# A change to a kernel

A Trainium2 kernel in raw Bass for eight cores. Each change is traced through the code before it is run; then its result is given, and at the end why.

## The inputs

From the reference program:

~~~python
D_MODEL = 2048
BATCH = 4
SEQ = 2048
DEPTH = 1
D_MIX = D_MODEL
ATTN_WIDTH = D_MIX // 2
GMLP_WIDTH = D_MIX - ATTN_WIDTH
ATTN_HEAD_DIM = 128
N_ATTN_HEADS = ATTN_WIDTH // ATTN_HEAD_DIM
DIFF_HALF = ATTN_HEAD_DIM // 2
ROPE_DIM = DIFF_HALF // 4
ROPE_THETA = 500000.0
N_GMLP_HEADS = 8
GMLP_HEAD_DIM = GMLP_WIDTH // N_GMLP_HEADS
CHUNK = 128
Q_BLOCK = 128
QK_WIDTH = N_ATTN_HEADS * 2 * DIFF_HALF
IN_WIDTH = 2 * QK_WIDTH + ATTN_WIDTH + 2 * GMLP_WIDTH
D_FF = 5632
CONV_WIDTH = 3
PLE_DIM = 256
EPS = 1e-6
kernel_name = "hybrid_diffattn_gmlp_convffn_encoder"
def setup_inputs(seed: int = 0) -> dict:
    key = jax.random.key(seed)
    ks = jax.random.split(key, 24)
    f32 = jnp.float32
    nrm = lambda k, shape, s: jax.random.normal(k, shape, f32) * s
    gain = lambda k, shape: 1.0 + 0.05 * jax.random.normal(k, shape, f32)
    L = DEPTH
    x = jax.random.normal(ks[0], (BATCH, SEQ, D_MODEL), f32)
    p = jax.random.normal(ks[1], (DEPTH, BATCH, SEQ, PLE_DIM), f32)
    positions = jnp.broadcast_to(jnp.arange(SEQ, dtype=jnp.int32), (BATCH, SEQ))
    return {
        "x": x,
        "p": p,
        "positions": positions,
        "g_mix": gain(ks[2], (L, D_MODEL)),
        "w_in": nrm(ks[3], (L, D_MODEL, IN_WIDTH), D_MODEL ** -0.5),
        "lambda_q1": nrm(ks[4], (L, DIFF_HALF), 0.1),
        "lambda_k1": nrm(ks[5], (L, DIFF_HALF), 0.1),
        "lambda_q2": nrm(ks[6], (L, DIFF_HALF), 0.1),
        "lambda_k2": nrm(ks[7], (L, DIFF_HALF), 0.1),
        "g_subln": gain(ks[8], (L, ATTN_HEAD_DIM)),
        "gmlp_ln_g": gain(ks[9], (L, GMLP_WIDTH)),
        "gmlp_ln_b": nrm(ks[10], (L, GMLP_WIDTH), 0.02),
        "w_spatial": nrm(ks[11], (L, N_GMLP_HEADS, CHUNK, CHUNK), CHUNK ** -0.5),
        "b_spatial": gain(ks[12], (L, N_GMLP_HEADS, CHUNK)),
        "w_out": nrm(ks[13], (L, D_MIX, D_MODEL), D_MIX ** -0.5),
        "g_ffn": gain(ks[14], (L, D_MODEL)),
        "w_up": nrm(ks[15], (L, D_MODEL, 2 * D_FF), D_MODEL ** -0.5),
        "conv_w": nrm(ks[16], (L, CONV_WIDTH, 2 * D_FF), CONV_WIDTH ** -0.5),
        "conv_b": nrm(ks[17], (L, 2 * D_FF), 0.02),
        "w_down": nrm(ks[18], (L, D_FF, D_MODEL), D_FF ** -0.5),
        "g_ple": gain(ks[19], (L, D_MODEL)),
        "w_ple_gate": nrm(ks[20], (L, D_MODEL, D_MODEL), D_MODEL ** -0.5),
        "w_ple_up": nrm(ks[21], (L, PLE_DIM, D_MODEL), PLE_DIM ** -0.5),
        "g_final": gain(ks[22], (D_MODEL,)),
    }
~~~

## The kernel

This version passes the check below. Parts that the changes do not touch are left out, as marked.

~~~python
import itertools
import math
from contextlib import ExitStack
import numpy as np
import concourse.bass as bass
import concourse.mybir as mybir
from concourse.bass_utils import run_bass_kernel_spmd
F32 = mybir.dt.float32
BF16 = mybir.dt.bfloat16
I32 = mybir.dt.int32
AF = mybir.ActivationFunctionType
ALU = mybir.AluOpType
# ... lines 13 to 19 left out
NB = 342
BLK = ((0, 342), (342, 342), (684, 342))
NT = 1026
# ... lines 23 to 27 left out
    def mark(self, key=None, by=1):
        self.n += by
        if key is not None:
            assert key not in self.value, key
            self.value[key] = self.n
        return self.sem, by
    def at(self, key):
        return self.sem, 1 if self.known is None else self.known[key]
# ... lines 36 to 38 left out
def build(known):
# ... lines 40 to 69 left out
    with ExitStack() as es:
        big = es.enter_context(nc.sbuf_tensor("big", [128, TOTAL], F32))
        ps = es.enter_context(nc.psum_tensor("ps", [128, 8, 512], F32))
        sigs = {}
        def sig(name):
            s = Sig(es.enter_context(nc.semaphore(name)), None if known is None else known["sig"][name])
            sigs[name] = s
            return s
# ... lines 78 to 109 left out
        ZR = carve(4128)
        ZRO = carve(4128)
        ZS = carve(3 * 2080)
# ... lines 113 to 128 left out
        xga = V(Z1, BF16, 16, 1152)
# ... lines 130 to 132 left out
        qT = V(Z4, BF16, 8, 1040)
        mixA = qT
# ... lines 135 to 141 left out
        rown = V(ZR, F32, 1032)
        roth = V(ZRO, F32, 1024)
        KS = [V(ZS + i * 2080, BF16, 1040) for i in range(3)]
        KB = [V(ZS + i * 1040, BF16, 512) for i in range(6)]
# ... lines 146 to 195 left out
        WK, WV, WKR, WQ, WO, WFF = 0, 6, 14, 28, 40, 88
# ... lines 197 to 203 left out
        for g, (p0, n) in enumerate(GROUPS):
# ... lines 205 to 207 left out
            stages.append(("down", g))
        WUP, WDN = {}, {}
        for kind, p in stages:
            if kind == "up":
                WUP[p] = len(wsrc)
                wsrc += [wup_d[p], wup_d[44 + p]]
            else:
                WDN[p] = len(wsrc)
                p0, n = GROUPS[p]
                wsrc += [wdn_d[j, :, p0:p0 + n, :] for j in range(16)]
        WG = len(wsrc)
        wsrc += [wg_d[t] for t in range(16)]
        NWT = len(wsrc)
        MID = (0, 6, 1, 2, 7, 3, 4, 8, 5, 0, 9, 6, 1, 10, 2, 7, 11, 3, 4, 12, 8, 5, 0, 9, 6)
        def wslot(n):
            if n < 60:
                return n % 6
            if n < 85:
                return MID[n - 60]
            return (n - 84) % 6 if n < WG + 6 else n - WG
        WOFF = [ZW + i * 4096 for i in range(6)] + [Z3 + i * 4096 for i in range(8)] + [Z4 + 20480 + i * 4096 for i in range(2)]
        def wt(n, a=16, b=128):
            return V(WOFF[wslot(n)], BF16, a, b)
        w_in = [sig("weight_slot%d" % i) for i in range(16)]
        w_done = {}
        x_in = [sig("x_slot%d" % i) for i in range(8)]
        c_in = {n: sig("const_" + n) for n in ("gcols", "invf", "lamv", "gsub", "lncols", "cw", "wsT", "bias", "pT", "wpu", "sel", "planes")}
# ... lines 235 to 240 stand in the diff
        y_tail = [sig("y_last_stored%d" % i) for i in range(2)]
        pe_k = sig("pe_keys_and_norms")
        pe_v = sig("pe_values")
        pe_g = sig("pe_gating_and_queries")
        pe_s = sig("pe_scores")
        pe_o = sig("pe_attention_sums")
        pe_w = sig("pe_output_projection")
        pe_u = sig("pe_up")
        pe_d = sig("pe_down")
        pe_p = sig("pe_gate")
        a_x = sig("act_x")
        a_t = sig("act_tables")
        a_g = sig("act_gating")
        a_e = sig("act_exp")
        a_n = sig("act_attention_norms")
        a_h = sig("act_residual")
        a_f = sig("act_ffn")
        a_p = sig("act_gate")
        d_c = sig("dve_constants")
        d_x = sig("dve_x_and_keys")
        d_t = sig("dve_tables")
        d_g = sig("dve_gating_and_queries")
        d_n = sig("dve_attention")
        d_m = sig("dve_mixing")
        d_h = sig("dve_residual")
        d_f = sig("dve_ffn")
        d_p = sig("dve_gate")
        p_x = sig("pool_x")
        p_f = sig("pool_ffn")
        p_g = sig("pool_gate")
        def used(n, s, key):
            w_done[n] = (s, key)
        XB = ((xgb, 0, roth, 8), (xgb, 1, roth, 12), (xga, 0, rown, 0), (xga, 1, rown, 4))
        x_src = [xo_d[bk, i] for bk in range(2) for i in range(8)] + [xa_d[bk, i] for bk in range(2) for i in range(8)]
        x_src += [xh_d[i] for i in range(2)]
        MORE = {0: (0, 1, 2, 3), 2: (4,), 3: (5,), 4: (6,), 5: (7,)}
# ... lines 277 to 291 stand in the diff
        LAG = 4
        def behind(s):
            u, hs = s // 32, s % 32
            if hs == 4 and u >= 2:
                return [("sub", u - 2)]
            if hs in (14, 15) and u >= 1:
                return [("row", u - 1, hs - 14)]
            return []
        ring = [i for s in range(NSTEP) for i in [("e", s)] + behind(s)]
        ring += [("sub", 22), ("row", 23, 0), ("row", 23, 1), ("sub", 23)]
        ring_bank = {item: i % 4 for i, item in enumerate(ring)}
        ring_before = {item: ring[i - 4] for i, item in enumerate(ring) if i >= 4}
        assert ring_bank["sub", 22] == 0
        SPATIAL = {24: 0, 8 * 32 + 8: 15}
        SPATIAL.update({32 * u + 8 + 16 * i: 2 * u - 1 + i for u in range(1, 8) for i in range(2)})
        SPATIAL_HALO = 8 * 32 + 20
        FILL = (0, 0, 0, 1, 1, 1, 2, 1, 1, 1, 2, 1, 1, 1, 2, 1)
        proj = [(b, j, n) for b in range(2) for j in range(16) for n in range(16)]
        fills = {}
        at_ = 0
        for s_ in range(9 * 32 + 6, NSTEP + 3):
            n = FILL[(s_ - 3) % 16]
            fills[s_] = proj[at_:at_ + n]
            at_ += n
        assert at_ % 16 == 0 and at_ + 32 == len(proj), at_
        rest = [proj[at_:at_ + 16], proj[at_ + 16:at_ + 32]]
        flush = {}
# ... lines 319 to 336 left out
        def tensor_program(pe):
            def mm(out, lhsT, rhs, start, stop):
                return pe.matmul(out, lhsT=lhsT, rhs=rhs, start=start, stop=stop)
            def weight(n):
                pe.wait_ge(*w_in[wslot(n)].at(n))
            def key_tile(t, blk, b):
# ... lines 343 to 346 left out
                for kc in range(16):
                    if t == 2 and kc % 2 == 0:
                        pe.wait_ge(*a_x.at(("copy", blk, kc // 2)))
                    elif t == 2:
                        pe.wait_ge(*p_x.at(8 * blk + kc // 2))
                    m = mm(ps[:, b, :], wt(w)[:, kc, :], xg[:, kc, c0:c0 + 512], kc == 0, kc == 15)
                m.then_inc(*pe_k.mark(("k", t, blk)))
                if blk == 3:
                    used(w, pe_k, ("k", t, blk))
            def norm_sums(key, acc, n, tiles, b):
                mm(ps[:, b, 0:n], onesf, acc[:, 0:n], True, True).then_inc(*pe_k.mark(("row", key)))
                for t in range(tiles):
                    m = mm(ps[:, b + 1, t:t + 1], acc[:, t * 128:(t + 1) * 128], onesf[:, 0:1], True, True)
# ... lines 360 to 382 left out
            def value_mm(n, b, kc, half):
                i = n % 16
                xg, t = (xgb, i) if i < 8 else (xga, i - 8)
                return mm(ps[:, b, :], xg[:, kc, t * 128:(t + 1) * 128], wt(WV + 4 * half + kc // 4, 4, 512)[:, kc % 4, :], kc == 0, kc == 15)
# ... lines 387 to 391 left out
            for n in range(12):
                b = value_bank(n)
                for kc in range(16):
                    if n == 0 and kc % 4 == 0:
                        weight(WV + kc // 4)
                    m = value_mm(n, b, kc, 0)
                m.then_inc(*pe_v.mark(("v", n)))
                value_side(n)
            for sx in range(4):
                for n in range(12, 16):
                    if sx == 0:
                        value_bank(n)
                    for kc in range(4 * sx, 4 * sx + 4):
                        m = value_mm(n, VBANK[n % 6], kc, 0)
                    if sx == 3:
                        m.then_inc(*pe_v.mark(("v", n)))
                        value_side(n)
                    elif n == 15:
                        m.then_inc(*pe_v.mark(("slice", sx)))
                used(WV + sx, pe_v, ("slice", sx) if sx < 3 else ("v", 15))
            for n in range(16, 32):
                b = value_bank(n)
                for kc in range(16):
                    if n == 16 and kc % 4 == 0:
                        weight(WV + 4 + kc // 4)
                    m = value_mm(n, b, kc, 1)
                m.then_inc(*pe_v.mark(("v", n)))
                value_side(n)
            for sx in range(4):
                used(WV + 4 + sx, pe_v, ("v", 31))
            for blk in range(4):
                for t in range(2):
                    b = 2 * (blk % 3) + t
                    if blk == 3:
                        pe.wait_ge(*d_x.at(("cos", 0)))
                    elif b < 4:
                        pe.wait_ge(*a_x.at(("v", vbank_before(32, b))))
# ... lines 429 to 448 stand in the diff
                    n = 9 * half + t
                    b = 6 + n % 2
                    if n < 2:
                        pe.wait_ge(*a_x.at(("v", vbank_before(32, b))))
                    else:
                        pe.wait_ge(*a_g.at(("v", n - 2)))
                    for kc in range(16):
                        if t == 0 and kc % 4 == 0:
                            weight(w + kc // 4)
# ... lines 458 to 464 stand in the diff
                                *pe_g.mark(("wsum", i)))
                for sx in range(4):
                    used(w + sx, pe_g, ("v", 9 * half + 8))
            for t in range(4):
                gate_rows(t)
# ... lines 470 to 476 stand in the diff
                    pe.wait_ge(*d_g.at("rot_s"))
                elif t == 3:
# ... lines 479 to 490 stand in the diff
                    pe.wait_ge(*a_n.at(("ln",) + before[1:]))
                else:
                    pe.wait_ge(*a_n.at(("rm_ln", before[1])))
            def scores(s):
                (b, hh), kt, c = units[s // 32], s % 32 // 2, s % 2
                if s % 32 == 0:
                    pe.wait_ge(*d_n.at(("qz", s // 32)))
                if s == 0:
                    for i in range(6):
                        pe.wait_ge(*kb_out[i].at("all"))
                ring_free(("e", s))
                mm(ps[:, ring_bank["e", s], 0:NB], kT[:, hh, kt * 128:(kt + 1) * 128], qz[s // 32 % 2][:, c, :], True, True).then_inc(*pe_s.mark(s))
            def weighted(s):
                (b, hh), kt, c, u = units[s // 32], s % 32 // 2, s % 2, s // 32
                pe.wait_ge(*a_e.at(s))
# ... lines 506 to 512 stand in the diff
            def row_sums(u, half):
                if half == 0:
                    if u:
                        pe.wait_ge(*d_n.at(("s3", u - 1)))
                    else:
                        pe.wait_ge(*a_g.at(("v", 16)))
                for w in range(16):
                    g = w % 4
                    m = mm(ps[32 * g:32 * g + 32, 6, 0:NB], onesb[:, 0:32], Pb[(16 * u + 8 * half + w // 2) % NP][:, w % 2, :],
                           half == 0 and w < 4, half == 1 and w >= 12)
                m.then_inc(*pe_o.mark(("sum", 2 * u + half)))
            bank7 = [(a_g, ("v", 17))]
            def spatial(n):
                grp, hh = n // 8, n % 8
                pe.wait_ge(*bank7[0][0].at(bank7[0][1]))
                if n == 0:
                    pe.wait_ge(*d_g.at(("vn", 8)))
                for i in range(4):
                    m = mm(ps[:, 7, i * 128:(i + 1) * 128], gel[:, 4 * grp + i, hh * 128:(hh + 1) * 128], wsTb[:, hh, :], True, True)
                m.then_inc(*pe_o.mark(("sp", n)))
                bank7[0] = (d_m, ("sp", n))
            def spatial_halo():
                pe.wait_ge(*bank7[0][0].at(bank7[0][1]))
                for hh in range(8):
                    m = mm(ps[:, 7, 2 * hh:2 * hh + 2], gel[:, 8, hh * 128:(hh + 1) * 128], wsTb[:, hh, 0:2], True, True)
                m.then_inc(*pe_o.mark("sp_halo"))
                bank7[0] = (d_m, "sp_halo")
            def sub_norm(u):
                ring_free(("sub", u))
                pe.wait_ge(*d_n.at(("sq3", u)))
                for n in range(3):
                    m = mm(ps[:, ring_bank["sub", u], 0:NB], onesb, SP3[n], n == 0, n == 2)
                m.then_inc(*pe_o.mark(("sub", u)))
            def row_sum(u, c):
# ... lines 547 to 550 left out
                mm(ps[:, ring_bank["row", u, c], 0:NB], selw[:, c, :], RP[2], True, True).then_inc(*pe_o.mark(("row", u, c)))
            def project(b, j, n):
                kc = (n + 8) % 16
# ... lines 554 to 562 left out
                if j == 0 and n >= 8:
                    pe.wait_ge(*d_n.at(("out", 8 * b + kc)))
                src = mixA if kc < 8 else mixG
                m = mm(ps[:, bk, 0:NB], wt(w)[:, kc, :], src[:, kc % 8, b * NB:(b + 1) * NB], n == 0, n == 15)
                if n == 15:
                    m.then_inc(*pe_w.mark((b, j)))
                    used(w, pe_w, (b, j))
                    if bk == 7:
                        bank7[0] = (d_h, (b, j))
            for s in range(NSTEP + LAG):
# ... lines 573 to 592 left out
                for item in behind(s):
                    if item[0] == "sub":
                        sub_norm(item[1])
                    else:
                        row_sum(item[1], item[2])
            def last_tile(m_, n0, n1):
# ... lines 599 to 614 left out
                for n in range(n0, n1):
                    kc = (n + 8) % 16
# ... lines 617 to 620 left out
                    src = mixA if kc < 8 else mixG
                    m = mm(ps[:, bk, 0:NB], wt(w)[:, kc, :], src[:, kc % 8, 2 * NB:NT], n == 0, n == 15)
                if n1 == 16:
                    m.then_inc(*pe_w.mark((2, m_)))
                    used(w, pe_w, (2, m_))
# ... lines 626 to 641 left out
            def up_tile(f, w):
                weight(w)
                bs = TB[f % 2]
# ... lines 645 to 651 left out
                for bi, (x0, n) in enumerate(BLK):
                    for i, kc in enumerate(OJ):
                        if f == 0 and bi == 0:
                            if kc in (13, 14):
                                pe.wait_ge(*d_h.at(("hg", kc)))
                            pe.wait_ge(*a_h.at(("hg", kc)))
                        m = mm(ps[:, bs[bi], 0:n], wt(w)[:, kc, :], hg[:, kc, x0:x0 + n], i == 0, i == 15)
                m.then_inc(*pe_u.mark(f))
                used(w, pe_u, f)
                if f == 0:
                    for b in range(3):
# ... lines 663 to 667 left out
                        mm(ps[:, 6 + b % 2, 0:NB], onesf, acc, True, True).then_inc(*pe_u.mark(("ss", b)))
            f = 0
            dn = 0
            for kind, p in stages:
# ... lines 672 to 677 left out
                else:
                    p0, n = GROUPS[p]
                    for j in range(16):
# ... lines 681 to 690 left out
                        for i in range(n - held):
                            if j == 0:
                                pe.wait_ge(*d_f.at(("act", p0 + i)))
                            for bk in range(2):
                                m = mm(ps[:, bs[bk], :], wt(w, n, 128)[:, i, :], actb[(p0 + i) % 31][:, bk * 512:(bk + 1) * 512], i == 0, i == n - 1)
                        if held and j == 1:
                            pe.wait_ge(*d_f.at(("act", p0 + n - 1)))
                            for d in (dn - 1, dn):
                                for bk in range(2):
                                    m = mm(ps[:, DB[d % 4][bk], :], wt(WDN[p] + d - dn + 1, n, 128)[:, n - 1, :],
                                           actb[(p0 + n - 1) % 31][:, bk * 512:(bk + 1) * 512], False, True)
                                m.then_inc(*pe_d.mark(d))
                                used(WDN[p] + d - dn + 1, pe_d, d)
                        elif not held:
                            m.then_inc(*pe_d.mark(dn))
                            used(w, pe_d, dn)
                        dn += 1
            def norm_sum(bk, again, b):
                c0, n = GB[bk]
                mm(ps[:, b, 0:n], onesf, hac3[:, c0:c0 + n], True, True).then_inc(*pe_p.mark(("ss", bk, again)))
            for bk, (c0, n) in enumerate(GB):
                for j in range(16):
# ... lines 713 to 726 left out
                    for kc in range(16):
                        if g == 0:
                            pe.wait_ge(*a_f.at(("xp", kc)))
                        m = mm(ps[:, ga, 0:n], wt(WG + j)[:, kc, :], xp[:, kc, c0:c0 + n], kc == 0, kc == 15)
# ... lines 731 to 747 left out
                    for kc in range(2):
                        m = mm(ps[:, pb, 0:n], wpu[:, kc, j * 128:(j + 1) * 128], pTb[:, kc, c0:c0 + n], kc == 0, kc == 1)
# ... lines 750 to 753 left out
            mm(ps[:, 0, 0:n], onesf, hac3[:, c0:c0 + n], True, False)
            pe.wait_ge(*a_p.at(("sq", 46)))
            mm(ps[:, 0, 0:n], onesf, sqc[0][:, 0:n], False, False)
            pe.wait_ge(*a_p.at(("sq", 47)))
            mm(ps[:, 0, 0:n], onesf, sqc[1][:, 0:n], False, True).then_inc(*pe_p.mark("last"))
        def scalar_program(ac):
# ... lines 760 to 779 left out
            def norm(key, dst, n, tile, tiles):
                ac.wait_ge(*d_x.at(("row", key)))
                act(dst, dst, AF.Ln).then_inc(*a_x.mark(("row_ln", key)))
                ac.wait_ge(*a_x.at(("row_ln", key)))
                act(dst, dst, AF.Exp, scale=-0.5).then_inc(*a_x.mark(("row", key)))
# ... lines 785 to 806 left out
            def value_side(n):
                for what, which in side_steps(n):
# ... lines 809 to 812 left out
                    elif what == "norm":
                        norm("halo", rown[:, 1024:1026], 2, 16, 1)
# ... lines 815 to 828 left out
                act(Vt[:, T, half * 512:(half + 1) * 512], ps[:, VBANK[n % 6], :], AF.Copy, scale=rtok[:, T:T + 1]).then_inc(
                    *a_x.mark(("v", n)))
                value_side(n)
            def gate_values(half):
                for t in range(9):
                    n = 9 * half + t
                    T = t if t < 8 else 16
                    ac.wait_ge(*pe_g.at(("v", n)))
                    if n == 8:
                        ac.wait_ge(*a_x.at(("col", "halo")))
                    act(gel[:, t, half * 512:(half + 1) * 512], ps[:, 6 + n % 2, :], AF.Gelu, scale=rtok[:, T:T + 1]).then_inc(
                        *a_g.mark(("v", n)))
            def gate_rows(t):
                ac.wait_ge(*d_g.at(("u", t)))
                act(uT[:, t, 0:NT], ut[t % 2][:, 0:NT], AF.Gelu).then_inc(*a_g.mark(("u", t)))
            for t in range(4):
                gate_rows(t)
            gate_values(0)
            for t in range(4, 8):
                gate_rows(t)
            ac.wait_ge(*d_g.at(("rot", 2, 1)))
            for c in range(2):
                dst, src = placed(qT, KS[1], 56, c, 0, NT)
                ac.dma_start(out=dst, in_=src).then_inc(*ks_out[1].mark(("q", 1) if c else None, 16))
            gate_values(1)
            def gate_rstd():
                ac.wait_ge(*d_g.at("mr"))
# ... lines 856 to 867 stand in the diff
                act(LA, LA, AF.Exp, scale=-1.0).then_inc(*a_n.mark(("inv", u)))
            def sub_log(u):
                if u == 0:
                    ac.wait_ge(*d_c.at("ones"))
                ac.wait_ge(*pe_o.at(("sub", u)))
                act(RM, ps[:, ring_bank["sub", u], 0:NB], AF.Ln, scale=1.0 / 128, bias=epsc).then_inc(*a_n.mark(("rm_ln", u)))
            def sub_rstd(u):
                ac.wait_ge(*a_n.at(("rm_ln", u)))
                act(RM, RM, AF.Exp, scale=-0.5).then_inc(*a_n.mark(("rm", u)))
            hsq_last = [None]
            def square(b, j):
                hd = h[:, j, b * NB:(b + 1) * NB]
                ac.wait_ge(*d_h.at((b, j)))
                if j == 0:
                    act(hacc[:, b * NB:(b + 1) * NB], hd, AF.Square).then_inc(*a_h.mark(("sq", b, j)))
                else:
                    if hsq_last[0]:
                        ac.wait_ge(*d_h.at(("sq",) + hsq_last[0]))
                    act(hsq, hd, AF.Square).then_inc(*a_h.mark(("sq", b, j)))
                    hsq_last[0] = (b, j)
            for s in range(NSTEP):
                u, hs, k = s // 32, s % 32, s // 2
                ac.wait_ge(*pe_s.at(s))
# ... lines 891 to 901 stand in the diff
                    else:
                        row_log(item[1], item[2])
                if u >= 2 and hs == 6:
                    sub_rstd(u - 2)
                if u >= 1 and hs == 16:
                    row_inverse(u - 1)
                if s in flush:
                    square(*flush[s])
            sub_log(22)
            sub_rstd(22)
            row_log(23, 0)
            row_log(23, 1)
            row_inverse(23)
            def mlp_rows(j):
                ac.wait_ge(*d_h.at((1, j)))
                act(hg[:, j, 0:2 * NB], h[:, j, 0:2 * NB], AF.Copy, scale=gcols[:, 1, j:j + 1]).then_inc(*a_h.mark(("hg0", j)))
            for j in OJ[:5]:
                mlp_rows(j)
            sub_log(23)
            sub_rstd(23)
            for b, j in flush_end:
                square(b, j)
            for m_ in range(16):
                j = OJ[m_]
                hd = h[:, j, 2 * NB:NT]
                ac.wait_ge(*d_h.at((2, m_)))
# ... lines 928 to 938 left out
            for kind, p in stages:
                if kind == "up":
                    for sel in range(2):
# ... lines 942 to 953 left out
                        act(ta[sel], hf[sel][:, 1:1025], AF.Identity, scale=cw[:, blk, 1:2], bias=cw[:, blk, 3:4]).then_inc(*a_f.mark(("mid", f)))
# ... lines 955 to 1018 left out
        def vector_program(ve):
            def tt(out, a, b, op):
                return ve.tensor_tensor(out=out, in0=a, in1=b, op=op)
# ... lines 1022 to 1044 left out
            def norm(key, dst, n, tile, tiles, b):
                ve.wait_ge(*pe_k.at(("row", key)))
                ts2(dst, ps[:, b, 0:n], 1.0 / D, EPS, ALU.mult, ALU.add).then_inc(*d_x.mark(("row", key)))
# ... lines 1048 to 1088 left out
            def halo(i):
                a = ACC[1]
                ve.wait_ge(*x_in[i].at(32 + i))
                tt(xga[:, 8 * i:8 * i + 8, 1024:1152], XS[i].rearrange("p (a b) -> p a b", a=8),
# ... lines 1093 to 1101 left out
            def table_step(what, which):
# ... lines 1103 to 1144 left out
                elif step == "H":
# ... lines 1146 to 1148 left out
                    tt(tab, tab, (roth, rown)[which][:, 0:n], ALU.mult).then_inc(*d_t.mark(key))
            for n in range(32):
                for what, which in side_steps(n):
                    if what == "halo":
                        halo(which)
                    elif what == "norm":
                        norm("halo", rown[:, 1024:1026], 2, 16, 1, 4)
                    elif what not in ("pos", "G0", "G1"):
                        table_step(what, which)
            for blk in range(4):
                bk = XB[blk][1]
                c, sn = (TO if blk < 2 else (TC, TS))
                c, sn = c[:, bk * 512:bk * 512 + 512], sn[:, bk * 512:bk * 512 + 512]
                b1 = 2 * (blk % 3)
                ve.wait_ge(*pe_k.at(("k", 0, blk)))
                if blk:
                    ve.wait_ge(*d_x.at(("rope", blk - 1, 1)))
                else:
                    ve.wait_ge(*pe_k.at(("col", "halo")))
                    ve.wait_ge(*d_t.at((1, "H1")))
                tt(RT[0], ps[:, b1, :], c, ALU.mult).then_inc(*d_x.mark())
                tt(RT[1], ps[:, b1, :], sn, ALU.mult).then_inc(*d_x.mark())
                ve.wait_ge(*pe_k.at(("k", 1, blk)))
                tt(RT[2], ps[:, b1 + 1, :], sn, ALU.mult).then_inc(*d_x.mark(("sin", blk)))
                tt(RT[3], ps[:, b1 + 1, :], c, ALU.mult).then_inc(*d_x.mark(("cos", blk)))
                i = k_slot()
                ve.wait_ge(*d_x.at(("sin", blk)))
                tt(KB[i], RT[0], RT[2], ALU.subtract).then_inc(*d_x.mark(("rope", blk, 0)))
                i = k_slot()
# ... lines 1178 to 1184 stand in the diff
                tt(b3(ut[t % 2]), ps[:, b:b + 3, 0:NB], b3(rown), ALU.mult).then_inc(*d_g.mark(("u", t)))
            def gate_stats(n):
                half, t = n // 9, n % 9
                ve.wait_ge(*a_g.at(("v", n)))
                ve.bn_stats(out=bnst[:, t, half, :], in_=gel[:, t, half * 512:(half + 1) * 512]).then_inc(*d_g.mark(("stats", n)))
                if half == 1:
                    ve.wait_ge(*d_g.at(("stats", n)))
                    ve.bn_aggr(out=bnmv[:, t, :], in_=bnst[:, t, :, :].rearrange("p a b -> p (a b)")).then_inc(*d_g.mark(("mean", t)))
            for t in range(4):
                gate_rows(t)
            for n in range(9):
                gate_stats(n)
            for t in range(4, 8):
                gate_rows(t)
            ve.wait_ge(*pe_g.at(("q", 0)))
            ve.wait_ge(*a_g.at(("u", 7)))
            tt(b3(ut[0]), ps[:, 0:3, 0:NB], b3(TC), ALU.mult).then_inc(*d_g.mark("rot_c"))
            tt(b3(ut[1]), ps[:, 0:3, 0:NB], b3(TS), ALU.mult).then_inc(*d_g.mark("rot_s"))
            ve.wait_ge(*pe_g.at(("q", 1)))
            for i in range(6):
                ve.wait_ge(*kb_out[i].at("all"))
            for bi, (x0, n) in enumerate(BLK):
                if bi:
                    ve.wait_ge(*d_g.at(("rot", bi - 1, 1)))
                tt(RQ[0], ps[:, 3 + bi, 0:NB], TS[:, x0:x0 + n], ALU.mult).then_inc(*d_g.mark(("sin", bi)))
                ve.wait_ge(*d_g.at(("sin", bi)))
                tt(KS[0][:, x0:x0 + n], ut[0][:, x0:x0 + n], RQ[0], ALU.subtract).then_inc(*d_g.mark(("rot", bi, 0)))
                tt(RQ[1], ps[:, 3 + bi, 0:NB], TC[:, x0:x0 + n], ALU.mult).then_inc(*d_g.mark(("cos", bi)))
                ve.wait_ge(*d_g.at(("cos", bi)))
                tt(KS[1][:, x0:x0 + n], RQ[1], ut[1][:, x0:x0 + n], ALU.add).then_inc(*d_g.mark(("rot", bi, 1)))
            def query_pad(u):
                b, hh = units[u]
                if u >= 2:
# ... lines 1218 to 1230 stand in the diff
                        ve.memset(qz[i], 0.0).then_inc(*d_g.mark(("zero", i)))
                s = (2, 0, 1, 2, 0, 1)[t - 2]
                b = TB[t % 2][0]
                ve.wait_ge(*pe_g.at(("q", t)))
                if t >= 3:
                    ve.wait_ge(*ks_out[s].at(("q", (0, 1, 2, 3, 4)[t - 3])))
                tt(b3(KS[s]), ps[:, b:b + 3, 0:NB], b3(rown), ALU.mult).then_inc(*d_g.mark(("q", t)))
            gate_stats(9)
            ve.wait_ge(*c_in["lncols"].at(0))
            ve.wait_ge(*c_in["bias"].at(0))
            for hh in range(8):
                if hh % 4 == 0:
# ... lines 1243 to 1255 stand in the diff
            def split_rows(u):
                src = ps[:, 6, 0:NB]
                ve.wait_ge(*pe_o.at(("sum", 2 * u + 1)))
                if u:
                    ve.wait_ge(*pe_o.at(("row", u - 1, 1)))
                else:
                    ve.wait_ge(*c_in["planes"].at(0))
                copy(RP[0], src).then_inc(*d_n.mark(("s3a", u)))
                ve.wait_ge(*d_n.at(("s3a", u)))
                stt(RS, RP[0], planes[:, 0:1], src, ALU.mult, ALU.add).then_inc(*d_n.mark(("s3b", u)))
                ve.wait_ge(*d_n.at(("s3b", u)))
                copy(RP[1], RS).then_inc(*d_n.mark(("s3c", u)))
                ve.wait_ge(*d_n.at(("s3c", u)))
                stt(RP[2], RP[1], planes[:, 1:2], RS, ALU.mult, ALU.add).then_inc(*d_n.mark(("s3", u)))
            def spatial(n):
                grp, hh = n // 8, n % 8
                sx = SPT[n % 2]
                ve.wait_ge(*pe_o.at(("sp", n)))
                if n >= 2:
                    ve.wait_ge(*d_m.at(("mix", n - 2)))
                else:
                    ve.wait_ge(*d_g.at("rot_s"))
                stt(sx.rearrange("p (a b) -> p a b", a=4), ps[:, 7, :].rearrange("p (a b) -> p a b", a=4), lncols[:, 0, hh:hh + 1],
                    biash[:, hh, :].unsqueeze(1).broadcast_to([128, 4, 128]), ALU.mult, ALU.add).then_inc(*d_m.mark(("sp", n)))
                dst = mixG[:, hh, grp * 512:(grp + 1) * 512]
                ve.wait_ge(*d_m.at(("sp", n)))
                tt(dst, dst, sx, ALU.mult).then_inc(*d_m.mark(("mix", n)))
# ... lines 1283 to 1335 left out
            for s in range(NSTEP + LAG):
# ... lines 1337 to 1352 left out
                if u < 23 and hs == 13:
                    query_pad(u + 1)
# ... lines 1355 to 1394 left out
            for kind, p in stages:
                if kind == "up":
                    for sel in range(2):
                        b = TB[f % 2][0]
# ... lines 1399 to 1484 left out
        def gpsimd_program(pl):
            def weight(n):
                src, s = wsrc[n], wslot(n)
# ... lines 1488 to 1495 left out
                dst = V(WOFF[s], BF16, 2048) if len(src.shape) == 2 else V(WOFF[s], BF16, src.shape[1], 128)
                pl.dma_start(out=dst, in_=src).then_inc(*w_in[s].mark(n, 16))
# ... lines 1498 to 1546 left out
        def sync_program(sp):
            def const(name, out, in_):
                sp.dma_start(out=out, in_=in_).then_inc(*c_in[name].mark(0, 16))
            def x_piece(p):
                if p >= 8:
                    sp.wait_ge(*a_x.at(("sq", (p - 8) // 8, (p - 8) % 8)))
                    sp.wait_ge(*p_x.at(p - 8))
                if p < 34:
                    sp.dma_start(out=XS[p % 8], in_=x_src[p]).then_inc(*x_in[p % 8].mark(p, 16))
            kb_n = [0]
            def move_keys(r0, blk, key):
                i = kb_n[0] % 6
                col = (1024 if blk < 2 else 0) + XB[blk][1] * 512
                sp.wait_ge(*d_x.at(key))
                for c in range(2):
                    dst, src = placed(kT, KB[i], r0, c, col, 512)
                    sp.dma_start(out=dst, in_=src).then_inc(*kb_out[i].mark(kb_n[0] if c else None, 16))
# ... lines 1564 to 1573 left out
                x_piece(8 + i)
            for blk in range(4):
                if blk < 3:
                    for i in range(4):
                        if 8 * blk + 12 + i < 34:
                            x_piece(8 * blk + 12 + i)
                if blk == 3:
                    const("lncols", lncols, lncols_d)
                    const("cw", cw, cw_d)
                    const("planes", planes, planes_d)
                for t in range(2, 8):
                    move_keys(8 * t - 16, blk, ("rest", t, blk))
                    if blk < 3 and t < 6 and 8 * blk + 14 + t < 34:
                        x_piece(8 * blk + 14 + t)
            sp.wait_ge(*a_x.at(("sq", 3, 7)))
            sp.wait_ge(*p_x.at(31))
            sp.dma_start(out=posi[:, 0:1024], in_=pos_d[0]).then_inc(*pos_in.mark(0, 16))
            sp.wait_ge(*d_t.at((0, "pos")))
            sp.dma_start(out=posi[:, 0:NT], in_=pos_d[1]).then_inc(*pos_in.mark(1, 16))
            for blk in range(4):
                for which in range(2):
                    move_keys(48 + 8 * which, blk, ("rope", blk, which))
            sp.wait_ge(*pe_k.at(("k", 1, 1)))
            const("bias", biash, bsb_d)
            def move_queries(s, r0, t):
                for c in range(2):
                    dst, src = placed(qT, KS[s], r0, c, 0, NT)
# ... lines 1601 to 1609 stand in the diff
                sp.dma_start(out=h[:, 2 * i:2 * i + 2, 512:684], in_=src_h[1][i][:, :, 0:172]).then_inc(*h_in[i].mark("first", 16))
            def residual_last(i):
                sp.wait_ge(*h_in[i].at("first"))
                sp.dma_start(out=h[:, 2 * i:2 * i + 2, 684:1024], in_=src_h[1][i][:, :, 172:512]).then_inc(*h_in[i].mark("last", 16))
            def residual_halo(i):
                src = xh_d[i].rearrange("p (a b) -> p a b", a=8)[:, :, 0:2]
                sp.dma_start(out=h[:, 8 * i:8 * i + 8, 1024:1026], in_=src).then_inc(*hh_in[i].mark("tail", 16))
            for u in range(1, 17):
                if 5 <= u <= 8:
                    continue
                sp.wait_ge(*a_e.at(32 * u + 12))
                if u <= 4:
                    residual_first(u - 1)
                elif u <= 12:
                    if u == 9:
                        sp.wait_ge(*d_m.at("sp_halo"))
                    residual_first(u - 5)
                else:
                    residual_last(u - 9)
            residual_halo(1)
            sp.wait_ge(*pe_o.at(("sum", 47)))
            residual_last(0)
            residual_last(1)
            sp.wait_ge(*pe_o.at(("sub", 23)))
            residual_last(2)
            residual_last(3)
            residual_halo(0)
            for g in list(range(32)) + list(range(32, 48, 2)):
                bk, j = g // 16, g % 16
                c0, n = GB[bk]
                sp.wait_ge(*(p_g if g in POOL_LAST else d_p).at(("y", g)))
                sp.dma_start(out=y_d[j, :, c0:c0 + n], in_=h[:, j, c0:c0 + n]).then_inc(*y_out[j % 4].mark(g, 16))
            for i in range(4):
                sp.wait_ge(*y_out[i].at(44 + i if i % 2 == 0 else 28 + i))
            for i in range(2):
                sp.wait_ge(*y_tail[i].at(45 + 2 * i))
# ... lines 1646 to 1736 left out
~~~

## The check

Each version is built for the chip and then run in the instruction-level simulator with its race detector on. The run must end, and the outputs must be finite and agree with the reference within bounds. A version can fail by a data race, a semaphore race, a deadlock, NaN or inf, wrong values, a read of memory that it has not written, or a refusal by the build. The simulator fills memory that was never written with NaN and refuses most reads of bytes that still belong to an earlier tile.

## Change 1, to the kernel above

~~~diff
--- before.py
+++ after.py
@@ -235,6 +235,7 @@
         pos_in = sig("positions")
         kb_out = [sig("k_piece%d_moved" % i) for i in range(6)]
         ks_out = [sig("q_piece%d_moved" % i) for i in range(3)]
+        last_q = [sig("last_q_block%d_moved" % i) for i in range(3)]
         h_in = [sig("residual%d" % i) for i in range(8)]
         hh_in = [sig("residual_halo%d" % i) for i in range(2)]
         y_out = [sig("y_stored%d" % i) for i in range(4)]
@@ -277,15 +278,17 @@
         SQN = [(b, i) for b in range(4) for i in range(1, 8)]
         VBANK = (6, 7, 0, 1, 2, 3)
         TB = ((0, 1, 2), (3, 4, 5))
+        def ubanks(t):
+            return TB[(t + 1) % 2] if t < 4 else TB[t % 2]
         units = [(b, hh) for b in range(3) for hh in range(8)]
         TABLE = ["pos", "ang"] + [s + str(i) for i in range(2) for s in "ABCDEFGH"]
         side = [("halo", 0), ("halo", 1)] + [(s, 0) for s in TABLE] + [("norm", 0)] + [(s, 1) for s in TABLE]
         def side_steps(n):
             a = sum(1 + (i + 1) % 2 for i in range(n))
             return side[a:] if n == 31 else side[a:a + 1 + (n + 1) % 2]
-        def placed(dst, src, r0, c, x0, n):
+        def placed(dst, src, r0, c, x0, n, s0=0):
             d0 = 64 * c + r0
-            return dst[d0:d0 + 8, :, x0:x0 + n], src[64 * c:64 * c + 64, 0:n]
+            return dst[d0:d0 + 8, :, x0:x0 + n], src[64 * c:64 * c + 64, s0:s0 + n]
         def vbank_before(n, b):
             return max((m for m in range(n) if VBANK[m % 6] == b), default=None)
         NSTEP = 32 * 24
@@ -429,20 +432,25 @@
                     else:
                         pe.wait_ge(*d_x.at(("col", "halo")))
                     key_tile(t, blk, b)
-            def own_tile(w, t, name):
+            def own_tile(w, t, name, banks):
                 weight(w)
                 for bi, (x0, n) in enumerate(BLK):
                     for kc in range(16):
-                        m = mm(ps[:, TB[t % 2][bi], 0:n], wt(w)[:, kc, :], xga[:, kc, x0:x0 + n], kc == 0, kc == 15)
-                m.then_inc(*pe_g.mark((name, t)))
-                used(w, pe_g, (name, t))
+                        m = mm(ps[:, banks[bi], 0:n], wt(w)[:, kc, :], xga[:, kc, x0:x0 + n], kc == 0, kc == 15)
+                    if (name, t) == ("q", 7):
+                        m.then_inc(*pe_g.mark((name, t, bi)))
+                if (name, t) == ("q", 7):
+                    used(w, pe_g, (name, t, 2))
+                else:
+                    m.then_inc(*pe_g.mark((name, t)))
+                    used(w, pe_g, (name, t))
             pe.wait_ge(*d_x.at(("halo_x", 1)))
             def gate_rows(t):
                 if t >= 2:
-                    pe.wait_ge(*d_g.at(("u", t - 2)))
+                    pe.wait_ge(*d_g.at(("u", 3 if t == 4 else t - 2)))
                 else:
-                    pe.wait_ge(*d_x.at(("cos", 3 - t)))
-                own_tile((16, 24)[t // 4] + t % 4, t, "u")
+                    pe.wait_ge(*d_x.at(("cos", 2 + t)))
+                own_tile((16, 24)[t // 4] + t % 4, t, "u", ubanks(t))
             def gate_values(half):
                 w = (20, 36)[half]
                 for t in range(9):
@@ -458,7 +466,7 @@
                         m = mm(ps[:, b, :], xga[:, kc, t * 128:(t + 1) * 128], wt(w + kc // 4, 4, 512)[:, kc % 4, :], kc == 0, kc == 15)
                     m.then_inc(*pe_g.mark(("v", n)))
                     if n == 9:
-                        pe.wait_ge(*d_g.at(("q", 7)))
+                        pe.wait_ge(*d_g.at(("q", 5)))
                         pe.wait_ge(*c_in["wsT"].at(0))
                         for i in range(2):
                             mm(ps[:, 4 + i, :], onesb, wsTb[:, 4 * i:4 * i + 4, :].rearrange("p a b -> p (a b)"), True, True).then_inc(
@@ -470,7 +478,7 @@
             gate_values(0)
             for t in range(4, 8):
                 gate_rows(t)
-            for t in range(8):
+            for t in range(7):
                 if t < 2:
                     pe.wait_ge(*d_g.at(("u", 6 + t)))
                 elif t == 2:
@@ -479,12 +487,14 @@
                     pe.wait_ge(*d_g.at(("rot", 2, 1)))
                 else:
                     pe.wait_ge(*d_g.at(("q", t - 2)))
-                own_tile(WQ + t, t, "q")
+                own_tile(WQ + t, t, "q", TB[t % 2])
             gate_values(1)
+            pe.wait_ge(*d_g.at(("bias", 7)))
+            own_tile(WQ + 7, 7, "q", TB[1])
             def ring_free(item):
                 before = ring_before.get(item)
                 if before is None:
-                    pe.wait_ge(*d_g.at(("q", 6 if ring_bank[item] < 3 else 7)))
+                    pe.wait_ge(*d_g.at(("q", 6) if ring_bank[item] < 3 else ("q", 7, 0)))
                 elif before[0] == "e":
                     pe.wait_ge(*a_e.at(before[1]))
                 elif before[0] == "row":
@@ -506,7 +516,7 @@
                 if kt == 0 and u:
                     pe.wait_ge(*d_n.at(("xo", u - 1, c)))
                 elif kt == 0:
-                    pe.wait_ge(*d_g.at(("bias", 7)))
+                    pe.wait_ge(*d_g.at(("q", 7, 1 + c)))
                 m = mm(ps[:, 4 + c, 0:NB], Vt[:, kt, hh * 128:(hh + 1) * 128], Pb[s // 2 % NP][:, c, :], kt == 0, kt == 15)
                 if kt == 15:
                     m.then_inc(*pe_o.mark(("o", u, c)))
@@ -856,12 +866,13 @@
                 act(mr, mr, AF.Ln).then_inc(*a_g.mark("mr_ln"))
                 ac.wait_ge(*a_g.at("mr_ln"))
                 act(mr, mr, AF.Exp, scale=-0.5).then_inc(*a_g.mark("mr"))
+            gate_rstd()
             def row_log(u, c):
                 ac.wait_ge(*pe_o.at(("row", u, c)))
                 if u:
                     ac.wait_ge(*d_n.at(("o", u - 1)))
                 else:
-                    ac.wait_ge(*d_g.at(("q", 7)))
+                    ac.wait_ge(*d_g.at(("q", 7, 2)))
                 act(LA[:, c, :], ps[:, ring_bank["row", u, c], 0:NB], AF.Ln).then_inc(*a_n.mark(("ln", u, c)))
             def row_inverse(u):
                 ac.wait_ge(*a_n.at(("ln", u, 1)))
@@ -891,11 +902,9 @@
                 if s % 2 == 0 and k >= NP and k % 8 == NP % 8:
                     ac.wait_ge(*pe_o.at(("sum", (k - NP) // 8)))
                 elif s == 22:
-                    ac.wait_ge(*ks_out[1].at(("q", 7)))
+                    ac.wait_ge(*last_q[2].at("moved"))
                     ac.wait_ge(*ks_out[2].at(("q", 5)))
                 act(Pb[k % NP][:, s % 2, :], ps[:, ring_bank["e", s], 0:NB], AF.Exp, scale=0.125).then_inc(*a_e.mark(s))
-                if s == 7:
-                    gate_rstd()
                 for item in behind(s):
                     if item[0] == "sub":
                         sub_log(item[1])
@@ -1178,7 +1187,7 @@
                 ve.wait_ge(*d_x.at(("cos", blk)))
                 tt(KB[i], RT[3], RT[1], ALU.add).then_inc(*d_x.mark(("rope", blk, 1)))
             def gate_rows(t):
-                b = TB[t % 2][0]
+                b = ubanks(t)[0]
                 ve.wait_ge(*pe_g.at(("u", t)))
                 if t >= 2:
                     ve.wait_ge(*a_g.at(("u", t - 2)))
@@ -1218,13 +1227,16 @@
                     ve.wait_ge(*pe_s.at(32 * (u - 1) - 1))
                 if u == 0:
                     for t in (5, 6, 7):
-                        ve.wait_ge(*ks_out[(2, 0, 1)[t - 5]].at(("q", t)))
+                        ve.wait_ge(*(ks_out[(2, 0)[t - 5]].at(("q", t)) if t < 7 else last_q[0].at("moved")))
+                if u == 1:
+                    for i in (1, 2):
+                        ve.wait_ge(*last_q[i].at("moved"))
                 if u < 2:
                     ve.wait_ge(*d_g.at(("zero", u)))
                 for c in range(2):
                     copy(qz[u % 2][64 * c:64 * c + 64, c, :], qT[64 * c:64 * c + 64, hh, b * NB:(b + 1) * NB]).then_inc(
                         *d_n.mark(("qz", u) if c else None))
-            for t in range(2, 8):
+            for t in range(2, 7):
                 if t == 3:
                     ve.wait_ge(*d_g.at(("rot", 2, 1)))
                     for i in range(2):
@@ -1243,13 +1255,17 @@
                     ve.wait_ge(*pe_g.at(("wsum", hh // 4)))
                 stt(biash[:, hh, :], ps[:, 4 + hh // 4, hh % 4 * 128:hh % 4 * 128 + 128], lncols[:, 1, hh:hh + 1], biash[:, hh, :],
                     ALU.mult, ALU.add).then_inc(*d_g.mark(("bias", hh)))
-            for n in range(10, 16):
-                gate_stats(n)
-            query_pad(0)
-            for n in range(16, 18):
+            for n in range(10, 18):
                 gate_stats(n)
             ve.wait_ge(*d_g.at(("mean", 8)))
             ts(mr, bnmv[:, :, 1], EPS, ALU.add).then_inc(*d_g.mark("mr"))
+            for bi, (x0, n) in enumerate(BLK):
+                if bi == 2:
+                    query_pad(0)
+                ve.wait_ge(*pe_g.at(("q", 7, bi)))
+                if bi == 0:
+                    ve.wait_ge(*ks_out[1].at(("q", 4)))
+                tt(KS[1][:, x0:x0 + n], ps[:, 3 + bi, 0:NB], rown[:, x0:x0 + n], ALU.mult).then_inc(*d_g.mark(("q", 7, bi)))
             ve.wait_ge(*a_g.at("mr"))
             for i in range(9):
                 ts2(gel[:, i, :], gel[:, i, :], bnmv[:, i, 0:1], mr[:, i:i + 1], ALU.subtract, ALU.mult).then_inc(*d_g.mark(("vn", i)))
@@ -1601,9 +1617,14 @@
                     sp.dma_start(out=dst, in_=src).then_inc(*ks_out[s].mark(("q", t) if c else None, 16))
             sp.wait_ge(*d_g.at(("rot", 2, 0)))
             move_queries(0, 48, 0)
-            for t in range(2, 8):
+            for t in range(2, 7):
                 sp.wait_ge(*d_g.at(("q", t)))
                 move_queries((2, 0, 1, 2, 0, 1)[t - 2], 8 * t - 16, t)
+            for bi, (x0, n) in enumerate(BLK):
+                sp.wait_ge(*d_g.at(("q", 7, bi)))
+                for c in range(2):
+                    dst, src = placed(qT, KS[1], 40, c, x0, n, x0)
+                    sp.dma_start(out=dst, in_=src).then_inc(*last_q[bi].mark("moved" if c else None, 16))
             src_h = [[xa_d[bk, i].rearrange("p (a b) -> p a b", a=2) for i in range(8)] for bk in range(2)]
             def residual_first(i):
                 sp.dma_start(out=h[:, 2 * i:2 * i + 2, 0:512], in_=src_h[0][i]).then_inc(*h_in[i].mark(None, 16))
~~~

### Trace

1. Hunks in order.
 - Three semaphores `last_q[0..2]` are added.
 - `ubanks(t)` gives banks 3-5, 0-2, 3-5, 0-2 for t=0..3 and TB[t%2] afterwards. `placed` gains a source offset `s0`.
 - `own_tile` takes banks; q tile 7 marks `("q",7,bi)` per bank. `gate_rows` waits change.
 - The wait before the wsum matmuls drops from q 7 to q 5. q 7 moves behind `gate_values(1)`.
 - `ring_free`, `weighted`, `row_log` and step 22 of ACT get new keys. `gate_rstd` moves ahead of the exp loop.
 - DVE `gate_rows` banks, `query_pad` waits, the query loop, and the order of stats, `mr` and q 7 change.
 - SP moves q 7 in three pieces.

2. u tiles. PE t=0 waits `("cos",2)` and writes banks 3, 4, 5. The key loop uses `2*(blk%3)+t`: blk 1 has banks 2,3, blk 2 has 4,5, blk 3 has 0,1. `("cos",2)` is the last DVE read of 4,5, and the blk 1 reads precede it. t=1 waits `("cos",3)` and writes 0-2, the banks of blk 3 plus bank 2 of blk 1. t=2 (3-5) waits u 0; t=3 (0-2) waits u 1. t=4 (0-2) follows t=3 on the same banks and waits `("u",3)`. t=5 (3-5) waits u 3, later than u 2. t=6 waits u 4 and t=7 waits u 5. DVE reads `ubanks(t)[0]`, the same banks. Queries 0 and 1 wait u 6 and u 7, on matching banks.

3. Does the earlier start of u 0 lose an order on DVE? PE no longer waits for cos 3 before u 0, so DVE's wait on u 0 no longer brings it. DVE itself executes `ve.wait_ge(*d_x.at(("cos", blk)))` for blk 3 before its last rope addition, ahead of `gate_rows(0)`. That order remains.

4. wsum banks. At n=9 PE waits q 5, whose DVE read covers banks 3-5; q 6 sits in 0-2. wsum writes 4 and 5, which are free. DVE reaches bias after q 6 and `gate_stats(9)`, waiting wsum 0 and 1. PE then waits `("bias",7)` before q 7 writes banks 3-5. Bank 3 was last read by q 5. Closed.

5. Can this order lock? The PE sequence is q 0..6, v 9..17, wait bias 7, q 7. DVE bias needs v 9 through ACT, and wsum; neither needs q 7. ACT finishes v 17 and then waits `"mr"`; DVE issues `mr` after stats 17 and mean 8, before it waits for q 7. ACT is free before step 0. The old call at s==7 is removed, so no key is marked twice. The vn loop waits `a_g "mr"`, available earlier than before.

6. Weights. Tile 35 is in slot 5, and tiles 36-39 are in slots 0-3, freed by q 2..5. Tile 40 needs tile 34 done; tile 41 needs 35 done, recorded as `used(w, pe_g, ("q",7,2))`. `gate_values(1)` needs nothing past 39, so a Pool queue stalled at 41 blocks nobody here. The lines of Pool's `weight` that form the wait are left out; it takes the stored pair `(s, key)` and that key is marked.

7. q 7 on DVE. bi=0 waits `("q",7,0)` and `ks_out[1].at(("q",4))`. KS[1] last held t=4 in the list (2,0,1,2,0), so its readers are done. Writes go to columns 0:342, 342:684, 684:1026. Each PSUM read is of bank 3+bi while PE may write bank 4+bi or later: different banks. DVE takes bf16 output in SBUF and one PSUM input, which is legal.

8. SP pieces. `placed(qT, KS[1], 40, c, x0, n, x0)` reads 64 rows by 342 columns and writes 8 rows by 8 by 342; the counts agree. Row 40 equals 8*7-16. Each `last_q[bi]` gets 16 for c=0 and 16 for c=1, and "moved" is 32, the total, so no partial sum passes.

9. `query_pad(0)` stands before bi=2. It reads qT columns 0:342 and waits q 5, q 6 and `last_q[0]`. Piece 0 needs only `("q",7,0)`, already issued by DVE. Unit 1 waits pieces 1 and 2; columns 342 and up are first used at u=8. No stale columns, no cycle.

10. Score banks. Ring banks 0-2 wait q 6; bank 3 waits `("q",7,0)`. `weighted` c=0 (bank 4) waits `("q",7,1)`, and c=1 (bank 5) waits `("q",7,2)`. `row_log(0,c)` waits `("q",7,2)`. The first exps can now run before the bi=2 multiply reads rown[684:1026]; only Pb[0..3] are at stake, since weighted(1) holds later scores. Their address is left out.

11. Step 22 of ACT. Before, qz 0 implied all three KS moves. Now ACT waits `last_q[2]` and `ks_out[2]`, but not `last_q[1]`. Does a path bring it? `query_pad(1)` waits it on DVE, yet PE asks for qz 1 only at s=32. So no wait on `last_q[1]` orders piece 1's read of KS[1] bytes 684-1367 before Pb[11].

12. Does Pb[11] or a later buffer cover those bytes? The Pb layout is left out. The passing wait names KS[1] and KS[2] but not KS[0], which fits buffers of 1368 bytes that begin inside KS[1]. Two buffers at the end of ZS would start at 6240-2736=3504, past KS[1] byte 1368 (ZS 3448), touching piece 2 alone. Three would touch piece 1 too. If they do, the Trainium skill page "DMA: Bandwidth & Descriptors" says a later descriptor's completion in one queue of one engine implies the earlier one has finished reading. Both pieces have slowest dims 8 and 64, so k=8 on the same lowest engines, and both leave from SP; the hazard is against a read. A detector that follows semaphores only could still report it. Open.

13. Stale names. Printed users of `("q",7)` on `d_g`, `pe_g` and `ks_out[1]` are all replaced. Semaphores grow from the printed 83 to 86, under the 256 on the core, of which some are reserved, even with room for unseen ones.

14. Weighing. Bank handoffs, the query order, weights and qT columns all close. The riskiest new access is Pb from step 22 over KS[1], closed for piece 2 by `last_q[2].at("moved")` and for piece 1 only by queue read order or the unseen layout. The forecast is a pass; if it fails, a data race there comes first.

Verdict before the run: it passes the check (chance of passing: 75 in 100).

### Result

The version passed the check. It also gave the right result on a Trainium2 chip.

## Why change 1 passed

A near version failed with a semaphore race:

~~~text
SemaphoreRace: DVE (I-18292) waits for semaphore $144 q_piece1_moved >= 96, which can be met by SP (I-21969) (incremented it to 80), SP (I-21970) (incremented it to 96) and also by SP (I-21970) (incremented it to 96), SP (I-21972) (incremented it to 112): on hardware the wait may pass after either.
~~~

From that version to this one:

~~~diff
--- before.py
+++ after.py
@@ -236,4 +236,5 @@
         kb_out = [sig("k_piece%d_moved" % i) for i in range(6)]
         ks_out = [sig("q_piece%d_moved" % i) for i in range(3)]
+        last_q = [sig("last_q_block%d_moved" % i) for i in range(3)]
         h_in = [sig("residual%d" % i) for i in range(8)]
         hh_in = [sig("residual_halo%d" % i) for i in range(2)]
@@ -902,5 +903,5 @@
                     ac.wait_ge(*pe_o.at(("sum", (k - NP) // 8)))
                 elif s == 22:
-                    ac.wait_ge(*ks_out[1].at(("q", 7, 2)))
+                    ac.wait_ge(*last_q[2].at("moved"))
                     ac.wait_ge(*ks_out[2].at(("q", 5)))
                 act(Pb[k % NP][:, s % 2, :], ps[:, ring_bank["e", s], 0:NB], AF.Exp, scale=0.125).then_inc(*a_e.mark(s))
@@ -1227,7 +1228,8 @@
                 if u == 0:
                     for t in (5, 6, 7):
-                        ve.wait_ge(*ks_out[(2, 0, 1)[t - 5]].at(("q", t) if t < 7 else ("q", 7, 0)))
+                        ve.wait_ge(*(ks_out[(2, 0)[t - 5]].at(("q", t)) if t < 7 else last_q[0].at("moved")))
                 if u == 1:
-                    ve.wait_ge(*ks_out[1].at(("q", 7, 2)))
+                    for i in (1, 2):
+                        ve.wait_ge(*last_q[i].at("moved"))
                 if u < 2:
                     ve.wait_ge(*d_g.at(("zero", u)))
@@ -1623,5 +1625,5 @@
                 for c in range(2):
                     dst, src = placed(qT, KS[1], 40, c, x0, n, x0)
-                    sp.dma_start(out=dst, in_=src).then_inc(*ks_out[1].mark(("q", 7, bi) if c else None, 16))
+                    sp.dma_start(out=dst, in_=src).then_inc(*last_q[bi].mark("moved" if c else None, 16))
             src_h = [[xa_d[bk, i].rearrange("p (a b) -> p a b", a=2) for i in range(8)] for bk in range(2)]
             def residual_first(i):
~~~

Query tile 7 in `KS[1]` is now moved in three pieces whose transfers can overlap. SP issues piece 1 once `("q", 7, 1)` is marked, and DVE marks that before `query_pad(0)` waits for piece 0.

In the near version all pieces raised `ks_out[1]`. Query 1 brings it to 32 and query 4 to 64. The halves of piece 0 bring it to 80 and 96, and the first half of piece 1 brings it to 112. DVE's wait for 96 can be met without I-21969: I-21970 and I-21972 suffice, which is the second pair in the message. `query_pad(0)` could then copy rows of `qT` that have not arrived.

The passing line is `.then_inc(*last_q[bi].mark("moved" if c else None, 16))`. Each semaphore receives only 16 + 16, and every wait asks for 32, its total, so both halves of that piece must land.

The rule is in the message and in the Trainium skill's page "DMA: Bandwidth & Descriptors": two DMAs in flight on one semaphore can fill each other's count. That the near version would read stale rows on a chip is likely, not run.

The trace in hindsight. The forecast was right. Step 8 decided it: each `last_q[bi]` reaches 32, "the total, so no partial sum passes"; step 9 closed the columns.

Step 13 is false: "the printed 83 to 86". The printed `sig` calls make 91 before the change and 94 after, still under the 256 on the core, of which some are reserved.

Steps 11 and 12 rest on the `Pb` layout, which is left out. The printed lines show no semaphore path from `last_q[1]` to `Pb[11]`. The pass settles that the detector reports no race there, but not whether the buffers miss piece 1 or whether the order of reads protects it. Step 10's doubt about `rown` against `Pb[0..3]` is likewise unreported by the detector. Step 6 partly rests on Pool's unprinted wait.

To carry over. When one DMA is split into pieces that are waited for separately, list which increments can be in flight at each wait. A wait below the semaphore's later totals needs every later increment ordered after the wait or after the increments that the wait counted, or a semaphore per piece.
